# A change to a kernel

A Trainium2 kernel in Tile for eight cores. Each change is traced through the code before it is run; then its result is given, and at the end why.

## The inputs

From the reference program:

~~~python
D_MODEL = 1024
BATCH = 1
SEQ = 2048
DEPTH = 1
CHUNK = 64
QBLOCK = 128
EPS = 1e-6
NEG_INF = -1e30
DA_HEADS = 4
DA_QK_DIM = 64
DA_V_DIM = 128
DA_WIDTH = DA_HEADS * DA_V_DIM
GDN_HEADS = 4
GDN_K_DIM = 128
GDN_V_DIM = 128
GDN_WIDTH = GDN_HEADS * GDN_V_DIM
CONV_K = 4
GDN_CONV_DIM = 2 * GDN_HEADS * GDN_K_DIM + GDN_HEADS * GDN_V_DIM
N_BRANCH = 2
N_GROUPS = 4
EXPERTS_PER_GROUP = 8
N_EXPERTS = N_GROUPS * EXPERTS_PER_GROUP
TOP_K = 2
D_EXPERT = 512
MOE_BLOCK = 128
IN_SPLITS = [DA_HEADS * 2 * DA_QK_DIM, DA_HEADS * 2 * DA_QK_DIM, DA_HEADS * DA_V_DIM,
             GDN_HEADS * GDN_K_DIM, GDN_HEADS * GDN_K_DIM, GDN_HEADS * GDN_V_DIM, GDN_HEADS * GDN_V_DIM,
             GDN_HEADS, GDN_HEADS, N_BRANCH * D_MODEL]
D_IN = sum(IN_SPLITS)
kernel_name = 'hybrid_diffattn_gdn_hmoe_adaln'
~~~

The reference program's inputs, by name, type and shape, before any split over the cores:

~~~text
x: bfloat16 [1, 2048, 1024]
c: bfloat16 [1, 1024]
w_ada: bfloat16 [1, 1024, 6144]
b_ada: bfloat16 [1, 6144]
norm1_gain: bfloat16 [1, 1024]
w_in: bfloat16 [1, 1024, 5640]
da_q_norm: bfloat16 [1, 64]
da_k_norm: bfloat16 [1, 64]
da_lambda_q1: bfloat16 [1, 64]
da_lambda_k1: bfloat16 [1, 64]
da_lambda_q2: bfloat16 [1, 64]
da_lambda_k2: bfloat16 [1, 64]
da_out_norm: bfloat16 [1, 128]
gdn_conv: bfloat16 [1, 4, 1536]
gdn_a_log: bfloat16 [1, 4]
gdn_dt_bias: bfloat16 [1, 4]
gdn_out_norm: bfloat16 [1, 128]
w_branch_a: bfloat16 [1, 512, 1024]
w_branch_b: bfloat16 [1, 512, 1024]
w_out: bfloat16 [1, 1024, 1024]
norm2_gain: bfloat16 [1, 1024]
w_group: bfloat16 [1, 1024, 4]
b_group: bfloat16 [1, 4]
w_router: bfloat16 [1, 1024, 32]
b_router: bfloat16 [1, 32]
w1: bfloat16 [1, 32, 1024, 512]
w3: bfloat16 [1, 32, 1024, 512]
w2: bfloat16 [1, 32, 512, 1024]
~~~

## The kernel

This version passes the check below. Parts that the changes do not touch are left out, as marked.

~~~python
import math
import numpy as np
import ml_dtypes
import concourse.bass as bass
from concourse import mybir
from concourse.kernels.custom_comms import mesh
F = mybir.dt.float32
H = mybir.dt.float16
FR = mybir.dt.float32r
B = mybir.dt.bfloat16
I32 = mybir.dt.int32
U32 = mybir.dt.uint32
ACT = mybir.ActivationFunctionType
OP = mybir.AluOpType
AX = mybir.AxisListType
G8 = [list(range(8))]
# ... lines 17 to 20 left out
def _consts():
# ... lines 22 to 42 left out
    sl = np.zeros((8, 1, 4096), np.float32)
# ... lines 44 to 52 left out
        sl[r, 0] = row.reshape(-1)
    bf = ml_dtypes.bfloat16
    misc = np.zeros((8, 128, 8), np.float32)
# ... lines 56 to 63 left out
def kernel(tc, ins, outs):
    nc = tc.nc
    dbg = {o.name: o for o in outs[1:]}
    V, S, T, P = nc.vector, nc.scalar, nc.tensor, nc.gpsimd
    pid = nc.partition_id()
    cf, cb, cm, csl, cmisc = _consts()
    d_cf = nc.inline_tensor(cf, name="c_f32")
    d_cb = nc.inline_tensor(cb, name="c_bf16")
    d_cm = nc.inline_tensor(cm, name="c_amask")
    d_sl = nc.inline_tensor(csl, name="c_slope")
    d_misc = nc.inline_tensor(cmisc, name="c_misc")
    x = ins["x"][0]
    w_in = ins["w_in"][0]
    from contextlib import ExitStack
    es = ExitStack()
    with es:
        pc = es.enter_context(tc.sbuf_pool(name="pc", bufs=1))
        ps = es.enter_context(tc.psum_pool(name="ps", bufs=1))
        def psum(shape, dt=F, tag="mm", name="pst"):
            return ps.tile(shape, dt, tag=tag, bufs={"mm": 3, "tp": 2, "at": 3}[tag], name=name)
        rows = pc.tile([96, 128], B, name="rows")
        V.memset(rows[:], 0.0)
        nc.scalar.dma_start(rows[0:8, :], ins["c"][0, :].rearrange("(k p) -> k p", p=128))
        nc.scalar.dma_start(rows[8:14, :], ins["b_ada"][0, :].rearrange("(k p) -> k p", p=128))
        nc.scalar.dma_start(rows[14:22, :], ins["norm1_gain"][0, :].rearrange("(k p) -> k p", p=128))
# ... lines 89 to 126 stand in the diff
            V.tensor_scalar(dst, src, eps, None, OP.add)
            P.tensor_tensor(dst, dst, negh[0:dst.shape[0], :].to_broadcast(list(dst.shape)), OP.pow)
        cols = pc.tile([128, 96], F, name="cols")
        pcol = psum([128, 96], B, tag="tp")
        T.transpose(pcol[:, 0:22], rows[0:22, :], identb[0:22, 0:22])
        V.tensor_copy(cols[:, 0:22], pcol[:, 0:22])
        pcol = psum([128, 96], B, tag="tp")
        T.transpose(pcol[:], rows[:], identb[0:96, 0:96])
# ... lines 135 to 140 stand in the diff
        S.activation(th[:], cols[:, 0:8], ACT.Tanh, scale=0.5)
        sc = pm.tile([128, 8], F, name="sc")
        V.scalar_tensor_tensor(sc[:], th[:], 1.0, cols[:, 0:8], OP.add, OP.mult)
        V.tensor_scalar(sc[:], sc[:], 0.5, None, OP.mult)
        s2 = pm.tile([128, 8, 2], B, name="s2")
        V.tensor_copy(s2[:, :, 0], sc[:])
        V.tensor_tensor(s2[:, :, 1], sc[:], s2[:, :, 0], OP.subtract)
        pmod = psum([128, 12], tag="tp")
# ... lines 149 to 151 left out
        m6 = pm.tile([128, 6], F, name="m6")
        m12 = pm.tile([128, 12], F, name="m12")
        V.tensor_copy(m12[:], pmod[:])
# ... lines 155 to 163 stand in the diff
        A2 = pc.tile([128, 8], F, name="A2")
        es_r = ExitStack()
        recv = es_r.enter_context(tc.sbuf_pool(name="recv", bufs=1))
        RA = recv.tile([97, 8, 512], FR, name="RA")
        RV = recv.tile([128, 8, 260], H, name="RV")
        RB = recv.tile([128, 8, 512], H, name="RB")
        RG = recv.tile([128, 8, 4], F, name="RG")
        zt = pc.tile([128, 2, 512], H, name="zt")
        gt = pc.tile([128, 2, 2048], H, name="gt")
        es_w = ExitStack()
        pw = es_w.enter_context(tc.sbuf_pool(name="pw", bufs=1))
        hT = pw.tile([128, 8, 2, 132], H, name="hT")
        def xnorm(dst, src, n):
            junk = pm.tile([128, 1024], F, tag="junk", bufs=1, name="junk")
            ss = pm.tile([128, 1], F, tag="ss", bufs=3, name="ss")
# ... lines 179 to 207 left out
        es_o = ExitStack()
        pC = es_o.enter_context(tc.sbuf_pool(name="pC", bufs=1, side="right"))
# ... lines 210 to 213 left out
        es_s = ExitStack()
        psnd = es_s.enter_context(tc.sbuf_pool(name="psnd", bufs=1, side="right"))
        def load_cols(c0, n=512):
            wf = pw.tile([128, 8, 512], B, tag="wf", bufs=5, name="wf")
            for hh in range(2):
                nc.sync.dma_start(wf[:, hh * 4:hh * 4 + 4, 0:n], w_in[hh * 512:(hh + 1) * 512, c0:c0 + n].rearrange("(k p) f -> p k f", p=128))
            return wf
        def tokmm(wf, n, t):
            pq = psum([128, 512], tag="mm")
# ... lines 223 to 233 stand in the diff
                j = sec * 4 + hd
                pq = psum([128, 2, 132], tag="mm")
                for k in range(8):
                    T.matmul(pq[:], wf[:, k, hd * 128:(hd + 1) * 128], hT[:, k, :, :], start=(k == 0), stop=(k == 7))
                y = pw.tile([128, 2, 128], F, tag="y", bufs=3, name="y")
                S.activation(y[:], pq[:, :, 1:129], ACT.Copy, scale=conv_c(0, j))
                for tap in range(1, 4):
                    V.scalar_tensor_tensor(y[:], pq[:, :, 1 + tap:129 + tap], conv_c(tap, j), y[:], OP.mult, OP.add)
                tt = pw.tile([128, 2, 128], F, tag="tt", bufs=3, name="tt")
                S.activation(tt[:], y[:], ACT.Tanh, scale=0.5)
                if sec < 2:
                    dst = sendB[:, 2 * hd:2 * hd + 2, sec * 128:sec * 128 + 128]
                    V.scalar_tensor_tensor(dst, tt[:], 1.0, y[:], OP.add, OP.mult)
                    sq = pw.tile([128, 2, 128], FR, tag="sq", bufs=2, name="sq")
                    P.tensor_tensor(sq[:], dst, dst, OP.mult)
                    for t in range(2):
                        T.matmul(psc[:, hd, t, :], sq[:, t, :], ones2r[:], start=True, stop=True)
                    src, c0 = [sendB[:, 2 * hd + t, 128:256] for t in range(2)], 256
                else:
                    sv = pw.tile([128, 2, 128], H, tag="sv", bufs=2, name="sv")
                    V.scalar_tensor_tensor(sv[:], tt[:], 1.0, y[:], OP.add, OP.mult)
                    src, c0 = [sv[:, t, :] for t in range(2)], 384
                if sec:
                    pt = psum([128, 2, 128], H, tag="at")
# ... lines 258 to 263 stand in the diff
        wf = load_cols(3584, 8)
        for t in range(2):
            pq = tokmm(wf, 8, t)
            V.tensor_copy(gv[:, t, :, 0:2], pq[:, 0:8].rearrange("p (e h) -> p h e", e=2))
        mesh.tile_mesh_alltoall_device(tc, RG[:], sendG[:], replica_groups=G8)
        mesh.tile_mesh_alltoall_device(tc, RB[:], sendB[:], replica_groups=G8)
# ... lines 270 to 273 left out
        wf = load_cols(1024)
        for t in range(2):
            pq = tokmm(wf, 512, t)
            src = pq[:].rearrange("p (h d) -> p h d", d=128)
            dst = sv4[:, :, t, 0:128].rearrange("p (h m) d -> p h m d", m=2)
            V.tensor_copy(dst[:, :, 0, :], src)
            S.copy(dst[:, :, 1, :], src)
        mesh.tile_mesh_alltoall_device(tc, RV[:], sendV[:], replica_groups=G8)
        sendQ = psnd.tile([64, 8, 512], FR, tag="send", name="sendQ")
# ... lines 283 to 289 stand in the diff
            for s in range(4):
                pq = psum([128, 2, 128], tag="mm")
                for k in range(8):
                    T.matmul(pq[:], wfs[:, k, g * 4 + s, :, :].rearrange("p e d -> p (e d)"), hT[:, k, :, 4:132], start=(k == 0), stop=(k == 7))
                pqf = pq[:].rearrange("p t f -> p (t f)")
                V.tensor_copy(raw4[:, s, :], pqf)
                sq = pw.tile([128, 256], FR, tag="sq", bufs=2, name="sq")
                S.activation(sq[:], pqf, ACT.Square)
                for t in range(2):
                    T.matmul(psc[:, s, t, :], sq[:, t * 128:(t + 1) * 128], half2r[:], start=True, stop=True)
            rq = pw.tile([128, 16], F, tag="rq", bufs=2, name="rq")
            rsq(rq[:], psc[:].rearrange("p s t e -> p (s t e)"), 64 * EPS)
            rqr = pw.tile([128, 16, 64], FR, tag="rqr2", bufs=1, name="rqr2")
            P.tensor_copy(rqr[:], rq[:].unsqueeze(2).to_broadcast([128, 16, 64]))
            for s in range(4):
# ... lines 305 to 308 left out
                V.scalar_tensor_tensor(sendQ[:, g * 4 + s, 0:256], raw4[0:64, s, :], cols[0:64, 80:81], prf[0:64, :], OP.mult, OP.mult)
                V.scalar_tensor_tensor(sendQ[:, g * 4 + s, 256:512], raw4[64:128, s, :], cols[64:128, 80:81], prf[64:128, :], OP.mult, OP.mult)
# ... lines 311 to 332 stand in the diff
        d_yr = [nc.dram_tensor("d_yr%d" % c, [2048, 512], B) for c in range(2)]
        zr = pc.tile([128, 512], B, name="zr")
        V.memset(zr[:], 0.0)
        for c in range(2):
            for hh in range(2):
# ... lines 338 to 346 stand in the diff
            V.tensor_reduce(sm[:], pr[:], AX.X, OP.add)
            ex = pl.tile([128, 2], F, name="ex")
            S.activation(ex[:], sm[:], ACT.Exp)
            V.tensor_tensor(nlam[:], ex[:, 1:2], ex[:, 0:1], OP.subtract)
            V.tensor_scalar(nlam[:], nlam[:], -0.2, None, OP.add)
        if "d_RA" in dbg:
            nc.sync.dma_start(dbg["d_RA"][:, :, :], RA[0:64].bitcast(F))
# ... lines 354 to 356 left out
            nc.sync.dma_start(dbg["d_z"][:, :, :], zt[:])
        if "stop1" in dbg:
            return
        g2b = pc.tile([128, 1024], F, name="g2b")
# ... lines 361 to 369 left out
        def prepare():
            for dst, c0 in ((g1b, 16), (g2b, 40)):
                for hh in range(2):
                    pb = psum([128, 512], tag="tp")
                    for k in range(4):
                        T.matmul(pb[:, k * 128:(k + 1) * 128], modc[:, c0 + hh * 4 + k:c0 + hh * 4 + k + 1].to_broadcast([128, 128]), ident, start=True, stop=True)
                    S.copy(dst[:, hh * 512:(hh + 1) * 512], pb[:])
            P.tensor_copy(wrf[:], wr[:])
            pb = psum([128, 36], tag="tp")
            for k in range(8):
                T.matmul(pb[:], modc[:, 24 + k:25 + k].to_broadcast([128, 128]), wrf[:, k, :], start=(k == 0), stop=(k == 7))
            V.tensor_tensor(rbf[:], pb[:], rb[:], OP.add)
            for k in range(8):
                P.tensor_scalar(wrf[:, k, :], wrf[:, k, :], A2[:, k:k + 1], None, OP.mult)
        sendC = psnd.tile([128, 8, 384], H, tag="send", name="sendC")
        es_g = ExitStack()
        pg = es_g.enter_context(tc.sbuf_pool(name="pg", bufs=1, side="right"))
        tri, blk = cst[:, 128:256], cst[:, 256:384]
        hm = [cst[:, 640:641], cst[:, 641:642]]
        onesf = pg.tile([128, 128], F, name="onesf")
# ... lines 390 to 398 stand in the diff
        V.tensor_scalar(dtf[:, 1:2], dtf[:, 1:2], -1.0, None, OP.mult)
        zb = pg.tile([128, 2, 8], F, name="zb")
        V.tensor_scalar(zb[:, 0, :], RG[:, :, 1], dtf[:, 0:1], None, OP.add)
        V.tensor_scalar(zb[:, 1, :], RG[:, :, 0], -1.0, None, OP.mult)
        ab = pg.tile([128, 2, 8], F, name="ab")
        S.activation(ab[:], zb[:], ACT.Abs)
        ln4 = pg.tile([128, 4, 8], F, name="ln4")
        S.activation(ln4[:, 0:2, :], ab[:], ACT.Exp, scale=-1.0)
# ... lines 407 to 409 left out
        sp = pg.tile([128, 2, 8], F, name="sp")
        V.scalar_tensor_tensor(sp[:], zb[:], 0.0, ln4[:, 0:2, :], OP.max, OP.add)
        ggc = pg.tile([128, 8], F, name="ggc")
# ... lines 413 to 458 left out
        for q4 in range(2):
            sl4 = slice(q4 * 4, q4 * 4 + 4)
            dg = lambda n: DG[:, n, sl4, :]
            msk = csb[:, 128:256].unsqueeze(1).to_broadcast([128, 4, 128])
# ... lines 463 to 478 left out
            pq = psum([128, 4, 128], tag="tp")
# ... lines 480 to 490 left out
        for n in range(6):
            for q4 in range(2):
# ... lines 493 to 498 left out
                X = pg2.tile([128, 4, 128], H, tag="X", bufs=2, name="X")
                S.copy(X[:], px_[:])
                py = psum([128, 4, 128], tag="mm")
# ... lines 502 to 538 left out
        for t in range(8):
# ... lines 540 to 542 left out
            S.copy(G[:, t, :], pG[:])
            po = psum([128, 2, 128], tag="mm")
            T.matmul(po[:], QK[:, t, :], uu[:, t, :].unsqueeze(1).to_broadcast([128, 2, 128]), start=True, stop=False)
            T.matmul(po[:], QD[:, t, :], St[:, 2 * t:2 * t + 2, 0:128], start=False, stop=True)
            S.copy(sendC[0:64, t, 256:384], po[0:64, 0, :])
            S.copy(sendC[64:128, t, 256:384], po[64:128, 1, :])
        Sin = pg3.tile([128, 128], FR, name="Sin")
        V.tensor_scalar(Sin[:], SE[:, bass.ds((pid // 2) * 2, 1), :].rearrange("p o f -> p (o f)"), misc[:, 5:6], None, OP.mult)
        for t in range(8):
            pf_ = psum([128, 128], tag="tp")
            T.matmul(pf_[:], G[:, t, :], Sin[:], start=True, stop=True)
            V.tensor_tensor(sendC[:, t, 256:384], sendC[:, t, 256:384], pf_[:], OP.add)
        prepare()
# ... lines 556 to 563 stand in the diff
            def grp(n, off, c, m):
                t, r0 = c // 2, (c % 2) * 4
                return RA[0:n, r0:r0 + m, off + t * 128:off + t * 128 + 128]
            def scores_max(g):
                for i in range(4 * g, 4 * g + 4):
                    for c in range(g + 1):
                        m = 4 if c < g else i - 4 * g + 1
                        n = m * 128
                        pq = psum([128, 512], tag="at")
                        last = c == g
                        T.matmul(pq[:, 0:n].rearrange("p (m f) -> p m f", f=128), qs(65, i), grp(65, 256, c, m), start=True, stop=not last)
                        if last:
                            T.matmul(pq[:, n - 128:n], identb, am[:, 0:128], start=False, stop=True)
                        V.tensor_reduce(mx[:, i, c:c + 1], pq[:, 0:n], AX.X, OP.max)
                    V.tensor_reduce(nm[:, i:i + 1], mx[:, i, :], AX.X, OP.max, negate=True)
# ... lines 579 to 584 left out
            def attend(g):
                PT = []
                for kt in range(4 * g + 4):
                    d = max(0, kt - 4 * g)
                    pq = psum([128, 512], tag="at")
# ... lines 590 to 610 left out
        es_g2.close()
        es_g.close()
        mesh.tile_mesh_alltoall_device(tc, recvC[:], sendC[:], replica_groups=G8)
        es_s.close()
        es_r.close()
        if "d_C" in dbg:
            nc.sync.dma_start(dbg["d_C"][:, :, :], recvC[:])
        if "stop2" in dbg:
            return
        rall = pc.tile([128, 8, 8], F, name="rall")
# ... lines 621 to 630 stand in the diff
        w1 = pwm.tile([128, 32, 512], B, name="w1")
        w3 = pwm.tile([128, 32, 512], B, name="w3")
        for j in range(4):
            nc.sync.dma_start(w1[:, j * 8:(j + 1) * 8, :], ins["w1"][0, bass.ds(pid + 8 * j, 1), :, :].rearrange("o (k p) f -> p (o k) f", p=128))
            nc.sync.dma_start(w3[:, j * 8:(j + 1) * 8, :], ins["w3"][0, bass.ds(pid + 8 * j, 1), :, :].rearrange("o (k p) f -> p (o k) f", p=128))
        with tc.sbuf_pool(name="po", bufs=1, side="right") as po_:
# ... lines 637 to 639 left out
            for t in range(2):
# ... lines 641 to 657 left out
                zv = zt[:, t, :].rearrange("p (h d) -> p h d", d=128)
# ... lines 659 to 661 left out
                for src, dst, gcol in ((oah, oaT, 78), (obh, obT, 79)):
                    pt = psum([128, 4, 128], H, tag="tp")
                    for h in range(4):
                        T.transpose(pt[:, h, :], src[:, h, :], identh[:])
                    S.activation(dst[:, :, t * 128:(t + 1) * 128], pt[:], ACT.Copy, scale=cols[:, gcol:gcol + 1])
            mT = po_.tile([128, 8, 256], H, name="mT")
            x1r = po_.tile([128, 2, 8, 128], F, name="x1r")
# ... lines 669 to 674 stand in the diff
                    cs = slice(c * 512, (c + 1) * 512)
                    pa_ = psum([128, 512], tag="mm")
                    pb = psum([128, 512], tag="mm")
                    for k in range(4):
                        T.matmul(pa_[:], oaT[:, k, t * 128:(t + 1) * 128], wa[:, k, cs], start=(k == 0), stop=(k == 3))
                    for k in range(4):
                        T.matmul(pb[:], obT[:, k, t * 128:(t + 1) * 128], wbb[:, k, cs], start=(k == 0), stop=(k == 3))
                    V.tensor_tensor(ma[:, 0, cs], gt[:, t, cs], pa_[:], OP.mult)
                    V.tensor_tensor(ma[:, 1, cs], gt[:, t, 1024 + c * 512:1536 + c * 512], pb[:], OP.mult)
                for hh in range(2):
                    pt = psum([128, 4, 128], tag="tp")
                    for k in range(4):
                        ks_ = slice((hh * 4 + k) * 128, (hh * 4 + k + 1) * 128)
                        for n in range(2):
                            T.matmul(pt[:, k, :], ma[:, n, ks_], identh[:], start=(n == 0), stop=(n == 1))
                    S.copy(mT[:, hh * 4:hh * 4 + 4, t * 128:(t + 1) * 128], pt[:])
                for c in range(2):
                    cs = slice(c * 512, (c + 1) * 512)
                    pm_ = psum([128, 512], tag="mm")
                    for k in range(8):
                        T.matmul(pm_[:], mT[:, k, t * 128:(t + 1) * 128], wo[:, k, cs], start=(k == 0), stop=(k == 7))
                    tg = po_.tile([128, 512], F, tag="tg", bufs=2, name="tg")
                    V.tensor_tensor(tg[:], pm_[:], g1b[:, cs], OP.mult)
                    P.tensor_tensor(x1[:, t, cs], tg[:], xo[:, t, cs], OP.add)
                junk = po_.tile([128, 1024], B, tag="junk2", bufs=2, name="junk2")
                ssx = po_.tile([128, 1], F, tag="ssx", bufs=2, name="ssx")
# ... lines 701 to 708 stand in the diff
                        T.transpose(pt[:, k, :], x1[:, t, (hh * 4 + k) * 128:(hh * 4 + k + 1) * 128], ident)
                    V.tensor_copy(x1r[:, t, hh * 4:hh * 4 + 4, :], pt[:])
                pl_ = psum([128, 36], tag="tp")
# ... lines 712 to 716 left out
                V.tensor_reduce(sm[:, 0:1], lg[:, 32:36], AX.X, OP.max)
# ... lines 718 to 720 left out
                V.tensor_scalar(sm[:, 8:12], lg[:, 32:36], sm[:, 0:1], None, OP.is_equal)
                V.tensor_scalar(sm[:, 8:12], sm[:, 8:12], 1e30, -1e30, OP.mult, OP.add)
                V.tensor_tensor(lg[:, 0:32].rearrange("p (g e) -> p g e", e=8), lg[:, 0:32].rearrange("p (g e) -> p g e", e=8), sm[:, 8:12].unsqueeze(2).to_broadcast([128, 4, 8]), OP.add)
# ... lines 724 to 728 left out
                V.tensor_tensor(sm[:, 4:5], v8[:, 1:2], v8[:, 0:1], OP.subtract)
# ... lines 730 to 734 left out
                e7 = po_.tile([128, 2], U32, tag="e7", bufs=2, name="e7")
                V.tensor_single_scalar(e7[:], i8[:, 0:2], 7, OP.bitwise_and)
                V.tensor_copy(gxf[:, 2 * t:2 * t + 2], e7[:])
                V.tensor_scalar(gxf[:, 2 * t:2 * t + 2], gxf[:, 2 * t:2 * t + 2], 256.0, float(t * 128), OP.mult, OP.add)
            pidx = po_.tile([128, 1], F, name="pidx")
            V.tensor_copy(pidx[:], csb[:, 1168:1169])
# ... lines 741 to 746 stand in the diff
            nc.sync.dma_start(dbg["d_rall"][:, :, :], rall[:])
        if "stop3" in dbg:
            return
        NB = 7
        with tc.sbuf_pool(name="pe", bufs=1, side="right") as pe:
# ... lines 752 to 769 stand in the diff
            m64 = M4[:].rearrange("p j t -> p (j t)")
            T.matmul(pp[:, 0:64], cst[:, 384:512], m64, start=True, stop=True)
            T.matmul(pp[:, 64:128], onesf[:], m64, start=True, stop=True)
# ... lines 773 to 782 left out
            V.tensor_scalar(thr[:], cst[:, 512:528], 128.0, None, OP.mult)
            V.tensor_tensor(cmpt[:], inc[:, :, 15:16].to_broadcast([128, 4, 16]), thr[:].unsqueeze(1).to_broadcast([128, 4, 16]), OP.is_gt)
            V.tensor_reduce(nblk[:], cmpt[:], AX.X, OP.add)
# ... lines 786 to 790 left out
            V.tensor_tensor(bst[:], bend[:], nblk[:], OP.subtract)
            V.tensor_scalar(bst[:], bst[:], 128.0, None, OP.mult)
            pos = pe.tile([128, 4, 16], F, name="pos")
            V.tensor_tensor(pos[:], inc[:], tot[:].rearrange("p (j t) -> p j t", t=16), OP.subtract)
            V.tensor_tensor(pos[:], pos[:], pp[:, 0:64].rearrange("p (j t) -> p j t", t=16), OP.add)
# ... lines 796 to 801 stand in the diff
            bex_ = pe.tile([128, 20, 4], F, name="bex_")
            V.tensor_tensor(bex_[:], cst[:, 512:532].unsqueeze(2).to_broadcast([128, 20, 4]), bend[:].unsqueeze(1).to_broadcast([128, 20, 4]), OP.is_ge)
            be_ = pe.tile([128, 24], F, name="be_")
            V.tensor_reduce(be_[:, 0:20], bex_[:], AX.X, OP.add)
            V.tensor_scalar(be_[:, 0:20], be_[:, 0:20], 3.0, None, OP.min)
            V.tensor_scalar(be_[:, 20:21], bend[:, 3:4], float(-NB), 0.0, OP.add, OP.max)
            bei = pe.tile([128, 24], I32, name="bei")
            V.tensor_copy(bei[:, 0:21], be_[:, 0:21])
            vals = pe.tile([128, 16, 6], B, name="vals")
# ... lines 811 to 818 stand in the diff
            V.tensor_single_scalar(gi_[:, 1, :], gi_[:, 0, :], 127, OP.bitwise_and)
# ... lines 820 to 844 stand in the diff
                return xg
            def up(xg, ev):
                xT = pe.tile([128, 8, 128], B, tag="xT", bufs=2, name="xT")
                pt = psum([128, 8, 128], B, tag="tp")
                for k in range(8):
                    T.transpose(pt[:, k, :], xg[:, k * 128:(k + 1) * 128], identb)
                for k in range(8):
                    if k % 2:
                        V.tensor_scalar(xT[:, k, :], pt[:, k, :], A2[:, k:k + 1], modc[:, 24 + k:25 + k], OP.mult, OP.add)
                    else:
                        S.activation(xT[:, k, :], pt[:, k, :], ACT.Identity, scale=A2[:, k:k + 1], bias=modc[:, 24 + k:25 + k])
                p1 = psum([128, 512], tag="mm")
                p3 = psum([128, 512], tag="at")
                for k in range(8):
                    T.matmul(p1[:], xT[:, k, :], w1[:, bass.ds(ev * 8 + k, 1), :].rearrange("p o f -> p (o f)"), start=(k == 0), stop=(k == 7))
                for k in range(8):
                    T.matmul(p3[:], xT[:, k, :], w3[:, bass.ds(ev * 8 + k, 1), :].rearrange("p o f -> p (o f)"), start=(k == 0), stop=(k == 7))
                th = pe.tile([128, 512], F, tag="th", bufs=2, name="th")
                S.activation(th[:], p1[:], ACT.Silu)
                hid = pe.tile([128, 512], B, tag="hid", bufs=2, name="hid")
                V.tensor_tensor(hid[:], th[:], p3[:], OP.mult)
                return hid
            def turn(hid, tag="hT2", bufs=NB):
                pt2 = psum([128, 4, 128], B, tag="tp")
                for k in range(4):
                    T.transpose(pt2[:, k, :], hid[:, k * 128:(k + 1) * 128], identb)
                hT2 = pe.tile([128, 4, 128], B, tag=tag, bufs=bufs, name="hT2")
                V.tensor_copy(hT2[:], pt2[:])
                return hT2
            def down(hT2, wts, ev, c, wcol, scol):
                py = psum([128, 512], tag="at")
# ... lines 876 to 882 stand in the diff
                    tc.declare_no_dep(ii, group="sc%d" % c, reason="distinct rows") if scs[c] else None
                    tc.add_to_no_dep_group("sc%d" % c, ii)
                    scs[c] = True
# ... lines 886 to 908 stand in the diff
                hid = up(xgs[b], evs[b])
                if prev is not None:
                    hTs.append(turn(prev))
                prev = hid
            hTs.append(turn(prev))
            for c in range(2):
# ... lines 915 to 932 stand in the diff
~~~

## The check

Each version is built for the chip and then run in the instruction-level simulator with its race detector on. The run must end, and the outputs must be finite and agree with the reference within bounds. A version can fail by a data race, a semaphore race, a deadlock, NaN or inf, wrong values, a read of memory that it has not written, or a refusal by the build. The simulator fills memory that was never written with NaN and refuses most reads of bytes that still belong to an earlier tile. Tile gives a tile its slot at its first write; tiles of one tag take their slots in the order in which the code first writes them, while other ready work may be reordered; a deadlock over slots is found when the kernel is built. The race detector takes semaphore waits and drains, with what follows from them, as order. Queue order serves between TensorE's matmuls and transposes, except in the row-tile case below; on another engine it does not order a compute instruction's write after an earlier compute instruction's read, whatever the distance. It also counts as data races, when nothing orders them, two engines on one PSUM bank and 32-partition quadrant, reads included; two matmuls from different row tiles of one tiling mode into one bank and quadrant; and two Pool instructions in which different Q7 cores both read or both write the same 16 partitions, the cores being counted from each operand's start partition. A wait on an engine's compute instruction covers its earlier compute instructions. Most reads of SBUF or PSUM bytes last written under another tensor's name are refused, padding included.

## Change 1, to the kernel above

~~~diff
--- before.py
+++ after.py
@@ -89,38 +89,40 @@
         es_m = ExitStack()
         pm = es_m.enter_context(tc.sbuf_pool(name="pmod", bufs=1, side="right"))
         csb = pc.tile([128, 1280], B, name="csb")
-        nc.sync.dma_start(csb[:], d_cb[:, :])
+        nc.sync.dma_start(csb[:, 0:128], d_cb[:, 0:128])
         wada = pm.tile([128, 8, 768], B, name="wada")
         wsrc = ins["w_ada"][0].rearrange("(k p) f -> p k f", p=128)
         for hh in range(2):
             nc.sync.dma_start(wada[:, hh * 4:hh * 4 + 4, :], wsrc[:, hh * 4:hh * 4 + 4, :])
-        cst = pc.tile([128, 642], F, name="cst")
-        nc.sync.dma_start(cst[:], d_cf[:, :])
-        misc = pc.tile([128, 8], F, name="misc")
-        nc.sync.dma_start(misc[:], d_misc[bass.ds(pid, 1), :, :].rearrange("o p f -> p (o f)"))
         xo = pc.tile([128, 2, 1024], B, name="xo")
         xh = pm.tile([8, 1024], B, name="xh")
         for t in range(2):
             nc.sync.dma_start(xo[:, t, :], x[bass.ds(pid * 128 + t * 1024, 128), :])
         nc.sync.dma_start(xh[0:4, :], x[bass.ds(((pid + 7) % 8) * 128 + 124, 4), :])
         nc.sync.dma_start(xh[4:8, :], x[bass.ds(pid * 128 + 1020, 4), :])
+        misc = pc.tile([128, 8], F, name="misc")
+        nc.sync.dma_start(misc[:], d_misc[bass.ds(pid, 1), :, :].rearrange("o p f -> p (o f)"))
+        cst = pc.tile([128, 642], F, name="cst")
         nc.scalar.dma_start(rows[22:30, :], ins["norm2_gain"][0, :].rearrange("(k p) -> k p", p=128))
         nc.scalar.dma_start(rows[30:78, :], ins["gdn_conv"][0].rearrange("t (j p) -> (t j) p", p=128))
         nc.scalar.dma_start(rows[78:79, :], ins["da_out_norm"][0:1, :])
         nc.scalar.dma_start(rows[79:80, :], ins["gdn_out_norm"][0:1, :])
         nc.scalar.dma_start(rows[80:81, 0:64], ins["da_q_norm"][0:1, :])
         nc.scalar.dma_start(rows[80:81, 64:128], ins["da_k_norm"][0:1, :])
-        ident = cst[:, 0:128]
+        ident_ = pc.tile([128, 128], F, name="ident_")
+        V.tensor_copy(ident_[:], csb[:, 0:128])
+        ident = ident_[:]
         identb = csb[:, 0:128]
         identr = pc.tile([128, 128], FR, name="identr")
         V.tensor_copy(identr[:], identb)
         identh = pc.tile([128, 128], H, name="identh")
         V.tensor_copy(identh[:], identb)
-        onesr = csb[:, 1024:1152]
         ones2r = pc.tile([128, 2], FR, name="ones2r")
-        V.tensor_copy(ones2r[:], csb[:, 1024:1026])
+        V.memset(ones2r[:].bitcast(F), 1.0)
         half2r = pc.tile([128, 2], FR, name="half2r")
-        V.tensor_copy(half2r[:], cst[:, 640:642])
+        V.memset(half2r[:].bitcast(F), 0.0)
+        V.memset(half2r[0:64, 0:1].bitcast(F), 1.0)
+        V.memset(half2r[64:128, 1:2].bitcast(F), 1.0)
         negh = pc.tile([128, 1], F, name="negh")
         V.memset(negh[:], -0.5)
         def rsq(dst, src, eps):
@@ -135,6 +137,7 @@
         V.tensor_copy(cols[:, 22:96], pcol[:, 22:96])
         conv_c = lambda t, j: cols[:, 30 + t * 12 + j:31 + t * 12 + j]
         V.tensor_scalar(cols[:, 78:79], cols[:, 78:79], 0.8, None, OP.mult)
+        V.tensor_scalar(cols[:, 79:80], cols[:, 79:80], 0.5, None, OP.mult)
         V.tensor_scalar(cols[64:128, 80:81], cols[64:128, 80:81], 8.0, None, OP.mult)
         modc = pc.tile([128, 48], F, name="modc")
         th = pm.tile([128, 8], F, name="th")
@@ -155,9 +158,12 @@
         mv = m12[:].rearrange("p (j t) -> p j t", t=2)
         V.tensor_tensor(m6[:], mv[:, :, 0], mv[:, :, 1], OP.add)
         V.tensor_tensor(m6[:], m6[:], cols[:, 8:14], OP.add)
-        m8 = pm.tile([128, 8, 6], F, name="m8")
+        m8 = pc.tile([128, 8, 6], F, name="m8")
+        rows_gate = pc.tile([1, 2], F, name="rows_gate")
         mesh.tile_mesh_allgather_device(tc, m8[:], m6[:], "R P F -> S P R F", replica_groups=G8)
         V.tensor_copy(modc[:], m8[:].rearrange("p r j -> p (r j)"))
+        dta = pc.tile([128, 2], B, name="dta")
+        lt = pc.tile([128, 4, 64], B, name="lt")
         A1 = pc.tile([128, 8], F, name="A1")
         V.scalar_tensor_tensor(A1[:], modc[:, 8:16], 1.0, cols[:, 14:22], OP.add, OP.mult)
         V.tensor_scalar(A1[:], A1[:], 32.0, None, OP.mult)
@@ -223,11 +229,26 @@
             for k in range(8):
                 T.matmul(pq[:, 0:n], hT[:, k, t, 4:132], wf[:, k, 0:n], start=(k == 0), stop=(k == 7))
             return pq
+        def gates_z(c, wf):
+            for t in range(2):
+                pq = tokmm(wf, 512, t)
+                tt = pw.tile([128, 512], F, tag="tz", bufs=2, name="tz")
+                S.activation(tt[:], pq[:], ACT.Tanh, scale=0.5)
+                if c == 4:
+                    V.scalar_tensor_tensor(zt[:, t, :], tt[:], 1.0, pq[:], OP.add, OP.mult)
+                else:
+                    V.tensor_scalar(gt[:, t, c * 512:(c + 1) * 512], tt[:], 0.5, 0.5, OP.mult, OP.add)
+        gcol = lambda c: 3072 if c == 4 else 3592 + c * 512
         sendB = psnd.tile([128, 8, 512], H, tag="send", name="sendB")
         sendG = psnd.tile([128, 8, 4], F, name="sendG")
         gv = sendG[:].rearrange("p (h t) e -> p t h e", t=2)
         for sec in range(3):
             wf = load_cols(1536 + sec * 512)
+            if sec == 0:
+                nc.sync.dma_start(rows_gate[:], m8[0:1, 7, 0:2])
+                nc.sync.dma_start(cst[:], d_cf[:, :])
+                nc.sync.dma_start(csb[:, 128:1280], d_cb[:, 128:1280])
+            wg = load_cols(gcol((4, 0, 1)[sec]))
             if sec < 2:
                 psc = psum([128, 4, 2, 2], tag="tp")
             for hd in range(4):
@@ -258,6 +279,8 @@
                     for t in range(2):
                         T.transpose(pt[:, t, :], src[t], identh[:])
                     S.mul(sendB[:, 2 * hd:2 * hd + 2, c0:c0 + 128], pt[:], 1.0 if sec == 1 else 0.5)
+                if hd == 1:
+                    gates_z((4, 0, 1)[sec], wg)
             if sec < 2:
                 for t in range(2):
                     V.tensor_copy(gv[:, t, :, 2 + sec], psc[:, :, t, 0])
@@ -283,7 +306,9 @@
         wqk = [load_cols(0), load_cols(512)]
         wfs = pw.tile([128, 8, 8, 2, 64], B, name="wfs")
         for qk in range(2):
-            (V, P)[qk].tensor_copy(wfs[:, :, :, qk, :], wqk[qk][:].rearrange("p k (s d) -> p k s d", d=64))
+            for hh in range(2):
+                src_ = wqk[qk][:, hh * 4:hh * 4 + 4, :].rearrange("p k (s d) -> p k s d", d=64)
+                V.tensor_copy(wfs[:, hh * 4:hh * 4 + 4, :, qk, :], src_) if qk == 0 else S.copy(wfs[:, hh * 4:hh * 4 + 4, :, qk, :], src_)
         for g in range(2):
             raw4 = pw.tile([128, 4, 256], F, tag="si4", bufs=2, name="raw4")
             psc = psum([128, 4, 2, 2], tag="tp")
@@ -311,22 +336,18 @@
         mesh.tile_mesh_alltoall_device(tc, RA[0:64, :, :], sendQ[:], replica_groups=G8)
         V.memset(RA[64:96, :, :].bitcast(F), 0.0)
         V.memset(RA[96:97, :, 256:512].bitcast(F), 1.0)
+        nc.sync.dma_start(dta[:, 0:1], ins["gdn_dt_bias"][0, bass.ds(pid // 2, 1)].partition_broadcast(128))
+        nc.sync.dma_start(dta[:, 1:2], ins["gdn_a_log"][0, bass.ds(pid // 2, 1)].partition_broadcast(128))
+        for n, nm in enumerate(("da_lambda_q1", "da_lambda_k1", "da_lambda_q2", "da_lambda_k2")):
+            nc.sync.dma_start(lt[:, n, :], ins[nm][0, :].partition_broadcast(128))
+        am = recv.tile([128, 256], B, name="am")
+        nc.sync.dma_start(am[:], d_cm[bass.ds(pid, 1), :, :].rearrange("o p f -> p (o f)"))
         nc.sync.dma_start(RA[64:65, :, :].rearrange("p r f -> p (r f)").bitcast(F), d_sl[bass.ds(pid, 1), :, :].rearrange("o p f -> p (o f)"))
-        wf = load_cols(3072)
-        for t in range(2):
-            pq = tokmm(wf, 512, t)
-            tt = pw.tile([128, 512], F, tag="tz", bufs=2, name="tz")
-            S.activation(tt[:], pq[:], ACT.Tanh, scale=0.5)
-            V.scalar_tensor_tensor(zt[:, t, :], tt[:], 1.0, pq[:], OP.add, OP.mult)
-        P.tensor_scalar(zt[:], zt[:], 0.5, None, OP.mult)
-        for c in range(4):
-            wf = load_cols(3592 + c * 512)
-            for t in range(2):
-                pq = tokmm(wf, 512, t)
-                tt = pw.tile([128, 512], F, tag="tz", bufs=2, name="tz")
-                S.activation(tt[:], pq[:], ACT.Tanh, scale=0.5)
-                V.tensor_scalar(gt[:, t, c * 512:(c + 1) * 512], tt[:], 0.5, 0.5, OP.mult, OP.add)
+        for c in (2, 3):
+            gates_z(c, load_cols(gcol(c)))
         es_w.close()
+        gate0 = pc.tile([1, 2], F, name="gate0")
+        nc.sync.dma_start(gate0[:], RA[0:1, 7, 510:512].bitcast(F))
         for wt_, nm_, kk in ((wa, "w_branch_a", 4), (wbb, "w_branch_b", 4), (wo, "w_out", 8)):
             nc.sync.dma_start(wt_[:], ins[nm_][0].rearrange("(k p) f -> p k f", p=128))
         d_y = [nc.dram_tensor("d_y%d" % c, [2048, 512], B) for c in range(2)]
@@ -338,9 +359,6 @@
                 nc.sync.dma_start(d_y[c][hh * 1024:(hh + 1) * 1024, :].rearrange("(c p) f -> p c f", p=128), zr[:].unsqueeze(1).to_broadcast([128, 8, 512]))
         nlam = pc.tile([128, 1], F, name="nlam")
         with tc.sbuf_pool(name="plam", bufs=1) as pl:
-            lt = pl.tile([128, 4, 64], B, name="lt")
-            for n, nm in enumerate(("da_lambda_q1", "da_lambda_k1", "da_lambda_q2", "da_lambda_k2")):
-                nc.sync.dma_start(lt[:, n, :], ins[nm][0, :].partition_broadcast(128))
             pr = pl.tile([128, 2, 64], F, name="pr")
             V.tensor_tensor(pr[:], lt[:, 0::2, :], lt[:, 1::2, :], OP.mult)
             sm = pl.tile([128, 2], F, name="sm")
@@ -390,9 +408,6 @@
         V.memset(onesf[:], 1.0)
         onesh = pg.tile([128, 128], H, name="onesh")
         V.memset(onesh[:], 1.0)
-        dta = pg.tile([128, 2], B, name="dta")
-        nc.sync.dma_start(dta[:, 0:1], ins["gdn_dt_bias"][0, bass.ds(pid // 2, 1)].partition_broadcast(128))
-        nc.sync.dma_start(dta[:, 1:2], ins["gdn_a_log"][0, bass.ds(pid // 2, 1)].partition_broadcast(128))
         dtf = pg.tile([128, 2], F, name="dtf")
         V.tensor_copy(dtf[:, 0:1], dta[:, 0:1])
         S.activation(dtf[:, 1:2], dta[:, 1:2], ACT.Exp)
@@ -556,8 +571,6 @@
         qs = lambda n, i: RA[0:n, i % 8, (i // 8) * 128:(i // 8) * 128 + 128]
         ks = lambda n, i: RA[0:n, i % 8, 256 + (i // 8) * 128:384 + (i // 8) * 128]
         with tc.sbuf_pool(name="pat", bufs=1) as pt_:
-            am = pt_.tile([128, 256], B, name="am")
-            nc.sync.dma_start(am[:], d_cm[bass.ds(pid, 1), :, :].rearrange("o p f -> p (o f)"))
             mx = pt_.tile([128, 16, 4], F, name="mx")
             nm = pt_.tile([128, 16], F, name="nm")
             V.memset(mx[:], -3e38)
@@ -621,10 +634,7 @@
         gidx = pc.tile([128, 4], U32, name="gidx")
         px1 = es.enter_context(tc.sbuf_pool(name="px1", bufs=1))
         x1 = px1.tile([128, 2, 1024], F, name="x1")
-        d_h = [nc.dram_tensor("d_h%d" % t, [128, 1024], B) for t in range(2)]
         d_hall = nc.dram_tensor("d_hall", [2048, 1024], B)
-        d_o = [nc.dram_tensor("d_o%d" % c, [256, 512], B) for c in range(2)]
-        d_oall = [nc.dram_tensor("d_oall%d" % c, [2048, 512], B) for c in range(2)]
         pwm = es.enter_context(tc.sbuf_pool(name="pwm", bufs=1))
         gate_ = pwm.tile([128, 2], H, name="gate_")
         nc.sync.dma_start(gate_[:, 0:2], recvC[:, 7, 382:384])
@@ -669,6 +679,8 @@
             xb = po_.tile([128, 2, 1024], B, name="xb")
             pay = po_.tile([128, 2, 4], F, name="pay")
             gxf = po_.tile([128, 4], F, name="gxf")
+            def send_rows(t):
+                mesh.tile_mesh_allgather_device(tc, d_hall[t * 1024:(t + 1) * 1024, :].rearrange("(r p) f -> p r f", p=128), xb[:, t, :], "R P F -> S P R F", replica_groups=G8)
             for t in range(2):
                 ma = po_.tile([128, 2, 1024], H, tag="ma", bufs=2, name="ma")
                 for c in range(2):
@@ -701,8 +713,8 @@
                 S.activation(junk[:], x1[:, t, :], ACT.Square, accum_out=ssx[:])
                 rsq(ssx[:], ssx[:], 1024 * EPS)
                 S.activation(xb[:, t, :], x1[:, t, :], ACT.Copy, scale=ssx[:, 0:1])
-                nc.sync.dma_start(d_h[t][:, :], xb[:, t, :])
-                mesh.tile_mesh_allgather_device(tc, d_hall[t * 1024:(t + 1) * 1024, :], d_h[t][:, :], replica_groups=G8)
+                if t == 0:
+                    send_rows(0)
                 for hh in range(2):
                     pt = psum([128, 4, 128], tag="at")
                     for k in range(4):
@@ -741,6 +753,7 @@
             V.tensor_scalar(gxf[:], gxf[:], pidx[:, 0:1], None, OP.add)
             V.tensor_copy(gidx[:], gxf[:])
             mesh.tile_mesh_allgather_device(tc, rall[:], pay[:].rearrange("p t f -> p (t f)"), "R P F -> S P R F", replica_groups=G8)
+            send_rows(1)
         es_o.close()
         if "d_x1" in dbg:
             nc.sync.dma_start(dbg["d_x1"][:, :, :], x1[:])
@@ -752,18 +765,11 @@
             w2 = pe.tile([128, 16, 1024], B, name="w2")
             rl = rall[:].rearrange("p r (t f) -> p (r t) f", f=4)
             M4 = pe.tile([128, 4, 16], F, name="M4")
-            tmpm = pe.tile([128, 16], F, name="tmpm")
-            wt = pe.tile([128, 16], F, name="wt")
-            V.memset(wt[:], 0.0)
-            for j in range(4):
-                ev = misc[:, 1 + j:2 + j]
-                V.tensor_scalar(M4[:, j, :], rl[:, :, 0], ev, None, OP.is_equal)
-                V.tensor_scalar(tmpm[:], rl[:, :, 1], ev, None, OP.is_equal)
-                for msk, wcol in ((M4[:, j, :], 2), (tmpm[:], 3)):
-                    tw = pe.tile([128, 16], F, tag="tw", bufs=2, name="tw")
-                    V.tensor_tensor(tw[:], msk, rl[:, :, wcol], OP.mult)
-                    V.tensor_tensor(wt[:], wt[:], tw[:], OP.add)
-                V.tensor_tensor(M4[:, j, :], M4[:, j, :], tmpm[:], OP.add)
+            Mb = pe.tile([128, 2, 4, 16], F, name="Mb")
+            evb = misc[:, 1:5].unsqueeze(2).to_broadcast([128, 4, 16])
+            for n in range(2):
+                V.tensor_tensor(Mb[:, n, :, :], rl[:, :, n].unsqueeze(1).to_broadcast([128, 4, 16]), evb, OP.is_equal)
+            V.tensor_tensor(M4[:], Mb[:, 0, :, :], Mb[:, 1, :, :], OP.add)
             onesf = pe.tile([128, 128], F, name="onesf2")
             V.memset(onesf[:], 1.0)
             pp = psum([128, 128], tag="mm")
@@ -796,6 +802,11 @@
             V.tensor_tensor(pos[:], pos[:], bst[:].unsqueeze(2).to_broadcast([128, 4, 16]), OP.add)
             V.tensor_scalar(pos[:], pos[:], 1.0, None, OP.add)
             V.tensor_tensor(pos[:], pos[:], M4[:], OP.mult)
+            ms = pe.tile([128, 2, 16], F, name="ms")
+            wt = pe.tile([128, 2, 16], F, name="wt")
+            V.tensor_reduce(ms[:], Mb[:].rearrange("p n j t -> p n t j"), AX.X, OP.add)
+            V.tensor_tensor(wt[:], ms[:], rl[:, :, 2:4].rearrange("p t n -> p n t"), OP.mult)
+            V.tensor_tensor(wt[:, 0, :], wt[:, 0, :], wt[:, 1, :], OP.add)
             gs = pe.tile([128, 16], F, name="gs")
             V.tensor_reduce(gs[:], pos[:].rearrange("p j t -> p t j"), AX.X, OP.add)
             V.tensor_scalar(gs[:], gs[:], -1.0, None, OP.add)
@@ -811,8 +822,8 @@
             V.tensor_copy(vals[:, :, 0], csb[:, 1152:1168])
             V.tensor_copy(vals[:, :, 1], csb[:, 1169:1185])
             V.tensor_copy(vals[:, :, 2], csb[:, 1168:1169].to_broadcast([128, 16]))
-            V.tensor_copy(vals[:, :, 3], wt[:])
-            V.tensor_tensor(vals[:, :, 4], wt[:], vals[:, :, 3], OP.subtract)
+            V.tensor_copy(vals[:, :, 3], wt[:, 0, :])
+            V.tensor_tensor(vals[:, :, 4], wt[:, 0, :], vals[:, :, 3], OP.subtract)
             V.memset(vals[:, :, 5], 1.0)
             gi_ = pe.tile([128, 3, 16], I32, name="gi_")
             V.tensor_copy(gi_[:, 0, :], gs[:])
@@ -820,25 +831,32 @@
             V.tensor_single_scalar(gi_[:, 2, :], gi_[:, 0, :], 7, OP.arith_shift_right)
             sb_ = pe.tile([128, 2, 16], F, name="sb_")
             V.tensor_copy(sb_[:], gi_[:, 1:3, :])
-            bq = pe.tile([128, 16, 20], B, name="bq")
-            V.tensor_tensor(bq[:], cst[:, 512:532].unsqueeze(1).to_broadcast([128, 16, 20]), sb_[:, 1, :].unsqueeze(2).to_broadcast([128, 16, 20]), OP.is_equal)
-            vb = pe.tile([128, 16, 20, 6], B, name="vb")
-            P.tensor_tensor(vb[:], bq[:].unsqueeze(3).to_broadcast([128, 16, 20, 6]), vals[:].unsqueeze(2).to_broadcast([128, 16, 20, 6]), OP.mult)
             OH = pe.tile([128, 16, 128], B, name="OH")
-            V.tensor_tensor(OH[:], cst[:, 512:640].unsqueeze(1).to_broadcast([128, 16, 128]), sb_[:, 0, :].unsqueeze(2).to_broadcast([128, 16, 128]), OP.is_equal)
-            pv = psum([128, 120], tag="tp")
-            for t in range(16):
-                T.matmul(pv[:], OH[:, t, :], vb[:, t, :, :].rearrange("p b v -> p (b v)"), start=(t == 0), stop=(t == 15))
-            sl = pe.tile([128, 20, 6], F, name="sl")
-            V.tensor_copy(sl[:], pv[:].rearrange("p (b v) -> p b v", v=6))
-            fx = pe.tile([128, 4, 20], F, name="fx")
-            V.scalar_tensor_tensor(fx[:, 0, :], sl[:, :, 1], 128.0, sl[:, :, 2], OP.mult, OP.add)
-            V.scalar_tensor_tensor(fx[:, 1, :], sl[:, :, 0], 128.0, sl[:, :, 2], OP.mult, OP.add)
-            V.tensor_scalar(fx[:, 3, :], sl[:, :, 5], -4096.0, 4096.0, OP.mult, OP.add)
-            V.tensor_tensor(fx[:, 1, :], fx[:, 1, :], fx[:, 3, :], OP.add)
-            V.tensor_tensor(fx[:, 2, :], sl[:, :, 3], sl[:, :, 4], OP.add)
-            ix = pe.tile([128, 2, 20], U32, name="ix")
-            V.tensor_copy(ix[:], fx[:, 0:2, :])
+            ohs = lambda e, r: e.tensor_tensor(OH[:, r, :], cst[:, 512:640].unsqueeze(1).to_broadcast([128, r.stop - r.start, 128]), sb_[:, 0, r].unsqueeze(2).to_broadcast([128, r.stop - r.start, 128]), OP.is_equal)
+            ohs(P, slice(10, 16))
+            def table(nb, bsrc, tag):
+                bq = pe.tile([128, 16, nb], B, name="bq" + tag)
+                V.tensor_tensor(bq[:], bsrc.unsqueeze(1).to_broadcast([128, 16, nb]), sb_[:, 1, :].unsqueeze(2).to_broadcast([128, 16, nb]), OP.is_equal)
+                vb = pe.tile([128, 16, nb, 6], B, name="vb" + tag)
+                V.tensor_tensor(vb[:], bq[:].unsqueeze(3).to_broadcast([128, 16, nb, 6]), vals[:].unsqueeze(2).to_broadcast([128, 16, nb, 6]), OP.mult)
+                if not tag:
+                    ohs(V, slice(0, 10))
+                pv = psum([128, nb * 6], tag="tp")
+                for t in range(16):
+                    T.matmul(pv[:], OH[:, t, :], vb[:, t, :, :].rearrange("p b v -> p (b v)"), start=(t == 0), stop=(t == 15))
+                sl = pe.tile([128, nb, 6], F, name="sl" + tag)
+                V.tensor_copy(sl[:], pv[:].rearrange("p (b v) -> p b v", v=6))
+                fx = pe.tile([128, 4, nb], F, name="fx" + tag)
+                V.scalar_tensor_tensor(fx[:, 0, :], sl[:, :, 1], 128.0, sl[:, :, 2], OP.mult, OP.add)
+                ix = pe.tile([128, 2, nb], U32, name="ix" + tag)
+                V.tensor_copy(ix[:, 0, :], fx[:, 0, :])
+                V.scalar_tensor_tensor(fx[:, 1, :], sl[:, :, 0], 128.0, sl[:, :, 2], OP.mult, OP.add)
+                V.tensor_scalar(fx[:, 3, :], sl[:, :, 5], -4096.0, 4096.0, OP.mult, OP.add)
+                V.tensor_tensor(fx[:, 1, :], fx[:, 1, :], fx[:, 3, :], OP.add)
+                V.tensor_tensor(fx[:, 2, :], sl[:, :, 3], sl[:, :, 4], OP.add)
+                V.tensor_copy(ix[:, 1, :], fx[:, 1, :])
+                return fx, ix
+            fx, ix = table(NB, cst[:, 512:512 + NB], "")
             def gather(gcol, tag="xg", bufs=NB):
                 xg = pe.tile([128, 1024], B, tag=tag, bufs=bufs, name="xg")
                 P.indirect_dma_start(out=xg[:], out_offset=None, in_=d_hall[:, :], in_offset=bass.IndirectOffsetOnAxis(ap=gcol, axis=0))
@@ -876,7 +894,7 @@
                 for k in range(4):
                     T.matmul(py[:], hT2[:, k, :], (wts[:, k, c * 512:(c + 1) * 512] if isinstance(ev, int) else wts[:, bass.ds(ev * 4 + k, 1), c * 512:(c + 1) * 512].rearrange("p o f -> p (o f)")), start=(k == 0), stop=(k == 3))
                 yo = pe.tile([128, 512], B, tag="yo", bufs=6, name="yo")
-                S.activation(yo[:], py[:], ACT.Copy, scale=wcol)
+                V.scalar_tensor_tensor(yo[:], py[:], wcol, g2b[:, c * 512:(c + 1) * 512], OP.mult, OP.mult)
                 ii = P.indirect_dma_start(out=d_y[c][:, :], out_offset=bass.IndirectOffsetOnAxis(ap=scol, axis=0), in_=yo[:], in_offset=None, bounds_check=2047, oob_is_err=False)
                 ii = ii.ins
                 if not isinstance(ev, int):
@@ -886,23 +904,23 @@
             scs = [False, False]
             load_ev = lambda col: nc.values_load(col, engines=[mybir.EngineType.PE], min_val=0, max_val=3, skip_runtime_bounds_check_because="clamped to 0..3 above")
             nx = nc.values_load(bei[0:1, 20:21], min_val=0, max_val=19 - NB, skip_runtime_bounds_check_because="at most 19 blocks hold 2048 slots of 4 experts")
+            bnum = pe.tile([128, 1], F, name="bnum")
+            V.memset(bnum[:], float(NB))
             with tc.For_i(0, nx, 1) as iv:
                 ev = load_ev(bei[0:1, bass.ds(iv + NB, 1)])
-                ixd = pe.tile([128, 2], U32, tag="ixd", bufs=2, name="ixd")
-                V.tensor_copy(ixd[:].unsqueeze(2), ix[:, :, bass.ds(iv + NB, 1)])
-                fxd = pe.tile([128, 1], F, tag="fxd", bufs=2, name="fxd")
-                V.tensor_copy(fxd[:], fx[:, 2, bass.ds(iv + NB, 1)])
+                fxd, ixd = table(1, bnum[:], "d")
+                V.tensor_scalar(bnum[:], bnum[:], 1.0, None, OP.add)
                 w2d = pe.tile([128, 4, 1024], B, tag="w2d", bufs=1, name="w2d")
                 evd = nc.values_load(bei[0:1, bass.ds(iv + NB, 1)], engines=[mybir.EngineType.SP], min_val=0, max_val=3, skip_runtime_bounds_check_because="clamped to 0..3 above")
                 nc.sync.dma_start(w2d[:], ins["w2"][0, bass.ds(pid + evd * 8, 1), :, :].rearrange("o (k p) f -> p (o k) f", p=128))
-                hTd = turn(up(gather(ixd[:, 0:1], "xgd", 1), ev), "hT2d", 1)
+                hTd = turn(up(gather(ixd[:, 0, 0:1], "xgd", 1), ev), "hT2d", 1)
                 for c in range(2):
-                    down(hTd, w2d, 0, c, fxd[:, 0:1], ixd[:, 1:2])
+                    down(hTd, w2d, 0, c, fxd[:, 2, 0:1], ixd[:, 1, 0:1])
+            xgs = [gather(ix[:, 0, b:b + 1]) for b in range(NB)]
             gate2 = pe.tile([1, 2], B, name="gate2")
-            nc.sync.dma_start(gate2[:], d_hall[2047:2048, 1022:1024])
+            nc.sync.dma_start(gate2[:], xgs[NB - 1][0:1, 0:2])
             for j in range(4):
                 nc.sync.dma_start(w2[:, j * 4:(j + 1) * 4, :], ins["w2"][0, bass.ds(pid + 8 * j, 1), :, :].rearrange("o (k p) f -> p (o k) f", p=128))
-            xgs = [gather(ix[:, 0, b:b + 1]) for b in range(NB)]
             evs, hTs, prev = [], [], None
             for b in range(NB):
                 evs.append(load_ev(bei[0:1, b:b + 1]))
@@ -915,18 +933,18 @@
                 for b in range(NB):
                     down(hTs[b], w2, evs[b], c, fx[:, 2, b:b + 1], ix[:, 1, b:b + 1])
                 mesh.tile_mesh_alltoall_device(tc, d_yr[c][:, :].rearrange("(s p j) f -> p s (j f)", s=8, p=128), d_y[c][:, :].rearrange("(s p j) f -> p s (j f)", s=8, p=128), "R P S F -> S P R F", replica_groups=G8)
+            for c in range(2):
+                cs = slice(c * 512, (c + 1) * 512)
+                ob_ = pe.tile([128, 2, 512], B, tag="ob_", bufs=2, name="ob_")
+                every = pe.tile([128, 8, 1024], B, tag="every", bufs=2, name="every")
                 for t in range(2):
                     ya = pe.tile([128, 512], B, tag="ya", bufs=2, name="ya")
                     yb = pe.tile([128, 512], B, tag="yb", bufs=2, name="yb")
                     for n, yy in ((0, ya), (1, yb)):
                         P.indirect_dma_start(out=yy[:], out_offset=None, in_=d_yr[c][:, :], in_offset=bass.IndirectOffsetOnAxis(ap=gidx[:, 2 * t + n:2 * t + n + 1], axis=0))
                     ys = pe.tile([128, 512], F, tag="ys", bufs=2, name="ys")
-                    cs = slice(c * 512, (c + 1) * 512)
-                    V.tensor_tensor(ys[:], ya[:], yb[:], OP.add)
-                    V.tensor_tensor(ys[:], ys[:], g2b[:, cs], OP.mult)
-                    ob_ = pe.tile([128, 512], B, tag="ob_", bufs=2, name="ob_")
-                    V.tensor_tensor(ob_[:], ys[:], x1[:, t, cs], OP.add)
-                    nc.sync.dma_start(d_o[c][t * 128:(t + 1) * 128, :], ob_[:])
-                mesh.tile_mesh_allgather_device(tc, d_oall[c][:, :], d_o[c][:, :], replica_groups=G8)
+                    V.tensor_tensor(ys[:], ya[:], x1[:, t, cs], OP.add)
+                    V.tensor_tensor(ob_[:, t, :], ys[:], yb[:], OP.add)
+                mesh.tile_mesh_allgather_device(tc, every[:], ob_[:].rearrange("p t f -> p (t f)"), "R P F -> S P R F", replica_groups=G8)
                 for t in range(2):
-                    nc.sync.dma_start(outs[0][0][t * 1024:(t + 1) * 1024, c * 512:(c + 1) * 512].rearrange("(r p) f -> r p f", r=8), d_oall[c][:, :].rearrange("(r t p) f -> t r p f", r=8, t=2)[t])
+                    nc.sync.dma_start(outs[0][0][t * 1024:(t + 1) * 1024, cs].rearrange("(r p) f -> p r f", r=8), every[:, :, t * 512:(t + 1) * 512])
~~~

### Trace

1. Hunks in order.
 - Head: `csb` is loaded in two parts and `cst` later; new `ident_`; `ones2r`/`half2r` come from memsets; column 79 is scaled by 0.5.
 - `m8` moves to `pc`; new `rows_gate`, `dta`, `lt` in `pc`.
 - `gates_z`/`gcol`: tags "wf", "tz", "mm"; tiles `zt`, `gt`.
 - `wfs` copies split over V and S.
 - `dta`, `lt` and `am` loads move; `am` goes to `recv`; new `gate0`.
 - `d_h`, `d_o`, `d_oall` removed; `send_rows` gathers from `xb`.
 - Routing: `Mb`, `ms`, `wt`, `OH` split P/V, `table` called for 7 blocks and, in the loop, for 1.
 - `down` multiplies by `g2b`; `gate2` reads `xgs[6]`.
 - Tail: `ob_` becomes [128,2,512]; new `every` [128,8,1024] bf16, bufs=2, in `pe`.

2. Is anything of `csb`/`cst` read before its new load? Early printed readers use `csb[:, 0:128]`, which the first DMA writes, and `ident` is now the copy `ident_`. `half2r` has 1 in column 0 for partitions 0-63 and in column 1 for 64-127. Printed readers of `cst[:, 128:256]` and `csb[:, 128:256]` come in the GDN part, after the `sec == 0` loads. Uses in left-out lines cannot be seen. The memset through `bitcast(F)` writes the bytes that the FR matmul operand names, under the same tensor.

3. Gate sections: `(4, 0, 1)[sec]` gives z, gate 0 and gate 1, then `(2, 3)` gives the rest: five sections, each once. Slots of "wf": sec 0 takes two, sec 1 two, sec 2 the fifth and then one of sec 0's two, whose matmuls were traced in sec 0. Matmuls and loads follow the same order, so no cycle. PSUM: `psc` holds one "tp" slot, `pq` rotates over three "mm" slots, and `pt` uses "at". `zt` loses its 0.5 and column 79 gains it; that column scales `obT`. The lines joining `zt` to `obh` are left out, but a linear product keeps the value.

4. Can the sync-queue gates hang? `rows_gate` reads `m8[0:1,7,0:2]`, [1,2] to [1,2], after the gather that fills it; that gather needs `wada`, issued earlier. `gate0` reads RA after the alltoall above it. `gate2` reads `xgs[6]`, whose gather needs `ix` and `d_hall` and nothing of `w2`. No gate waits on something queued behind it.

5. `send_rows(t)`: destination [128,8,1024], row t*1024+r*128+p, the layout the removed gather gave. Source `xb[:, t, :]` is [128,1024]. `send_rows(1)` is inside the `po_` block, so `xb` is live. The helper's body is not shown; its pattern string is the one already used for `m8` and `rall`, there with SBUF destinations.

6. Routing: `Mb[:, n, j, t]` is (choice n == expert j); M4 is the sum over n, as before. `ms` sums over j, and `wt[:, 0, :]` becomes the sum of both masked weights. All shapes are [128,2,16] or [128,4,16]. `OH` rows 0-9 are written by V and 10-15 by P; disjoint bytes, all operands in SBUF, so Pool touches no PSUM. Matmul t = 0, 9, 10, 15 reads a written row.

7. `table(1, bnum[:], "d")`: first trip compares with 7, second with 8, matching `iv + NB`. Every broadcast is [128,16,1] or [128,16,1,6]; `pv` has 6 columns. The last trip increments `bnum` with no reader left. `fxd[:, 2, 0:1]` and the two `ixd` columns are [128,1]. New names end in "d", so the loop's tables need not share slots with the first call's. Correct as printed.

8. `down`: `py` is the only PSUM tensor input; `wcol` and `g2b` are in SBUF and `prepare()` wrote `g2b`. The tail drops its multiplication by `g2b`, so the value agrees up to bf16 rounding.

9. Tail layout: `every[:, r, :]` holds core r's two halves; rows t*1024+r*128+p receive `every[:, r, t*512:...]`. The indices agree.

10. Does the tail fit? `every` is 8*1024*2 = 16384 bytes a slot, two slots: 32768. Tiles of `pe` in bytes: w2 32768; w2d 8192; xg 7*2048 = 14336; xgd 2048; xT 4096; th 4096; hid 2048; hT2 7168; hT2d 1024; yo 6144; ya and yb 4096; ys 4096; ob_ 4096; OH 4096; every 32768. Sum: 131072.

11. What is live beside it? `pwm` and `px1` are entered on `es`, which lasts to the end: w1 and w3 are 32*512*2 = 32768 each, 65536; x1 is 2*1024*4 = 8192. With `pe` that is 204800.

12. `pc` is live too: csb 2560, cst 2568, xo 4096, zt 2048, gt 8192, zr 1024, g2b 4096, ident_ 512, identr 512, identh 256, rows 256, cols 384, lt 512, modc 192, m8 192, rall 256. Sum: 27656. Total 232456, before the small `pe` tiles (`onesf2` 512, `Mb` 512, `vb` 1344 and others) and small `pc` tiles.

13. Limit: the Trainium skill gives 224 KiB active per partition on trn2, about 208 KiB after the descriptor scratch, so about 212992 usable and 229376 at most. The printed total exceeds both, the first by about 19464.

14. Could the removed parts pay for it? From `pe` go `tw`, `tmpm`, the 20-block `bq` and `vb`, and half of the old `ob_`: a few KiB. The removed `d_h`, `d_o` and `d_oall` were in DRAM. Without `every`, and with the old 2048-byte `ob_`, the same sum is 197640 before small tiles, which fits; so this way of counting agrees with the passing version.

15. Could `every` take the bytes of `w2` or `xg` once those are dead? Slots are shared within a tag, and `every` has its own tag in the same open pool, with two slots. No `pe` tile is closed before the tail. Reuse across tags could save it, and no printed line asks for that.

16. Weighing: the routing, gates and tail indices hold on the printed lines. The space for two `every` slots beside `w1`, `w3`, `w2` and `pc` does not, and that is met at build time, before any run. The forecast is a refusal for lack of SBUF; the remaining doubt is how the builder packs tags in a pool.

Verdict before the run: the build refuses it (chance of passing: 17 in 100).

### Result

The version was refused by the build.

~~~text
AssertionError: tensor_tensor on nc.gpsimd: is_equal with in0 dt.float32, in1 dt.float32 and out dt.bfloat16 has no Pool-engine datapath: with a floating-point out the Pool engine runs only pow, or add, subtract and mult on floating-point inputs (neuron-cc: NCC_IBIR766 "the Pool engine only supports pow/add/subtract/mult for float TensorTensor", or NCC_IXCG966 / NCC_IXCG083 when in0 is a 32- or 64-bit integer); use nc.vector.tensor_tensor
~~~

## Trying a fix

The message refuses a `tensor_tensor` on `nc.gpsimd` with `is_equal`, float32 inputs and a bfloat16 out. The printed call that fits is `ohs(P, slice(10, 16))`: the lambda compares `cst[:, 512:640]` with `sb_[:, 0, r]`, both F, into `OH`, which is B. With a floating-point out, a `tensor_tensor` on the Pool engine runs only pow, or add, subtract and mult on floating-point inputs. Before the change Vector built all sixteen rows of `OH`; the change gave rows 10 to 15 to Pool. Step 6 checked bytes and PSUM for this split, not the operation. A repair can compare those six rows on an engine whose `tensor_tensor` has `is_equal`. Vector already does so for rows 0 to 9, with the same lambda and dtypes. The other printed `is_equal` calls are on `V`, and no other printed Pool call compares.

~~~diff
--- before.py
+++ after.py
@@ -834,5 +834,5 @@
             OH = pe.tile([128, 16, 128], B, name="OH")
             ohs = lambda e, r: e.tensor_tensor(OH[:, r, :], cst[:, 512:640].unsqueeze(1).to_broadcast([128, r.stop - r.start, 128]), sb_[:, 0, r].unsqueeze(2).to_broadcast([128, r.stop - r.start, 128]), OP.is_equal)
-            ohs(P, slice(10, 16))
+            ohs(V, slice(10, 16))
             def table(nb, bsrc, tag):
                 bq = pe.tile([128, 16, nb], B, name="bq" + tag)
~~~

All sixteen rows of `OH` are now compared on Vector, in two disjoint slices, and the operation is the one the passing version used for the whole tile, so this refusal should go. No tile or byte is added. The refusal may have come before SBUF placement, so the space total of steps 10 to 13, with two `every` slots of 16384 bytes, is still untested and is the main risk; a race in the reordered tail is a smaller one. Chance of passing: 57 in 100.

The patched version was refused by the build.

~~~text
ValueError: Not enough space for pool "pe" with 134.28125 kb per partition, max_allocated=0 in MemoryType.SB. There was 108.4375 kb per partition left
Pool allocated at kernel.py:764
~~~

### A second try, on top of the first

The first fault is gone; the space fault that it hid now shows. Pool `pe` asks 134.28125 KiB a partition and 108.4375 are left, so 25.84375 are missing. Steps 10 to 13 found this shortage from their own totals. The line that sets it off is `every`, [128, 8, 1024] bf16 with `bufs=2`: twice 16 KiB under a tag of its own. One slot fewer saves only 16 KiB. A repair has to find at least 25.84375 KiB without dropping the gather into SBUF. `w1` and `w3` in `pwm` hold 32 KiB each and have no reader after the last `up`, yet `pwm` stays open. Giving `every` their tags, one per half `c`, takes all 32 KiB out of `pe` and keeps two separate destinations.

~~~diff
--- before.py
+++ after.py
@@ -639,6 +639,6 @@
         gate_ = pwm.tile([128, 2], H, name="gate_")
         nc.sync.dma_start(gate_[:, 0:2], recvC[:, 7, 382:384])
-        w1 = pwm.tile([128, 32, 512], B, name="w1")
-        w3 = pwm.tile([128, 32, 512], B, name="w3")
+        w1 = pwm.tile([128, 32, 512], B, tag="w1", name="w1")
+        w3 = pwm.tile([128, 32, 512], B, tag="w3", name="w3")
         for j in range(4):
             nc.sync.dma_start(w1[:, j * 8:(j + 1) * 8, :], ins["w1"][0, bass.ds(pid + 8 * j, 1), :, :].rearrange("o (k p) f -> p (o k) f", p=128))
@@ -937,5 +937,5 @@
                 cs = slice(c * 512, (c + 1) * 512)
                 ob_ = pe.tile([128, 2, 512], B, tag="ob_", bufs=2, name="ob_")
-                every = pe.tile([128, 8, 1024], B, tag="every", bufs=2, name="every")
+                every = pwm.tile([128, 8, 1024], B, tag=("w1", "w3")[c], name="every")
                 for t in range(2):
                     ya = pe.tile([128, 512], B, tag="ya", bufs=2, name="ya")
~~~

`pe` falls to 102.28125 KiB, 6.15625 below what is left, and `pwm` does not grow, since a 16 KiB tile fits a 32 KiB slot. Each `every` waits for the last matmul on `w1` or `w3`, which waits for nothing in the tail, so no slot cycle arises. New risks are the collective's writes into a reused slot, for which tag "send" is only a precedent on the source side, and faults in the gathers or the loop that the build has not yet reached. Chance of passing: 73 in 100.

The patched version passed the check.

The passing run confirms both mends together. The space message came only once the Pool comparison was gone, so each was needed, while the run tested neither alone. The patched version was not run on a chip. It cures both faults and keeps the gather into SBUF with two destinations. It gives up Pool's share of `OH` and makes `every` wait for `w1` and `w3`. By the count of bytes the slot of `w2` could serve too, with one destination for both halves; that was not run.

## Why change 1 failed

Two rules decide, both from the build's messages. A Pool `tensor_tensor` with a floating-point output may run pow, or add, subtract and mult on floating-point inputs, and no comparison. The passing kernel compared with `V.tensor_tensor(OH[:], ...)`, so the Vector engine protected it there.

A pool must fit whole into what the open pools leave of a partition. Before the change the gathered output stood in DRAM as `d_oall`, so `pe` held no `every`. Tiles of one tag in a pool share its `bufs` slots, each sized to the largest tile, so here, where a 16 KiB `every` fits a 32 KiB slot, a dead weight tile's slot costs nothing more.

The trace in hindsight. The forecast was right, and the cause it named was real, but it was not the one that stopped the build first. Steps 10 to 13 forecast a lack of SBUF; the Pool `is_equal` came before it and hid it until the second run.

Step 6 put rows 10-15 on P and checked only memory, "so Pool touches no PSUM", omitting the operation. Its "All shapes are [128,2,16] or [128,4,16]" is also false: `Mb` is [128,2,4,16], the reduce into `ms` reads it as [128,2,16,4], and `wt[:, 0, :]` is [128,16].

Step 14 is false in "half of the old `ob_`": none goes; `ob_` grows from 2048 to 4096 bytes.

Step 16 is false in "the routing, gates and tail indices hold on the printed lines": the routing's Pool comparison is refused.

The sums 131072, 204800, 27656, 232456 and 197640 recount correctly. The second message bears them out: 134.28125 KiB is 137504 bytes, or 6432 above step 10's sum, which the small tiles of step 12 explain. The shortage of 26464 bytes is the 19464 of step 13, those 6432, and 568 more, likely mostly the small tiles of the other pools. Steps 2, 3 and 5 left doubts on unseen lines; the patched version passed with those parts unchanged.

To carry over. When a change moves part of an elementwise operation from the Vector engine to Pool, check the operation and its dtypes as well as the memory: with a floating-point output, a `tensor_tensor` comparison such as `is_equal` is refused there, while pow, and add, subtract and mult on floating-point inputs, are accepted. A refusal shows only the first fault, so a shortage of SBUF counted from the code still has to be mended.
